# A change to a kernel

A Trainium2 kernel in Tile. Each change is traced through the code before it is run; then its result is given, and at the end why.

## The inputs

From the reference program:

~~~python
D_MODEL = 1024
BATCH = 1
SEQ = 4096
DEPTH = 1
DEC_BATCH = 1
DEC_SEQ = 32
PAST_LEN = 1024
CHUNK = 64
D_MIX = 2 * D_MODEL
SSD_WIDTH = D_MODEL
SSD_HEAD_DIM = 64
SSD_HEADS = SSD_WIDTH // SSD_HEAD_DIM
SSD_GROUPS = 2
SSD_STATE = 128
SSD_CONV_W = 4
SSD_CHUNK = CHUNK
CONV_DIM = SSD_WIDTH + 2 * SSD_GROUPS * SSD_STATE
GMLP_WIDTH = D_MIX - SSD_WIDTH
GMLP_GROUPS = 8
GMLP_GROUP_DIM = GMLP_WIDTH // GMLP_GROUPS
GMLP_CHUNK = 128
D_IN_PROJ = SSD_WIDTH + CONV_DIM + SSD_HEADS + 3 * GMLP_WIDTH
EPS = 1e-6
kernel_name = "hybrid_ssd_gmlp_stream_step"
_drawn_inputs = setup_inputs
def setup_inputs(seed: int = 0) -> dict:
    key = jax.random.key(seed)
    ks = jax.random.split(key, 24)
    f32 = jnp.float32
    nrm = lambda k, s: jax.random.normal(k, s, dtype=f32)
    dt0 = jnp.exp(jax.random.uniform(ks[10], (DEPTH, SSD_HEADS), dtype=f32,
                                     minval=np.log(1e-3), maxval=np.log(1e-1)))
    return {
        "x_prompt": nrm(ks[0], (BATCH, SEQ, D_MODEL)),
        "x_sample": nrm(ks[1], (DEC_BATCH, DEC_SEQ, D_MODEL)),
        "state_conv": nrm(ks[2], (DEPTH, DEC_BATCH, SSD_CONV_W - 1, CONV_DIM)),
        "state_ssm": 0.1 * nrm(ks[3], (DEPTH, DEC_BATCH, SSD_HEADS, SSD_HEAD_DIM, SSD_STATE)),
        "c_prompt": nrm(ks[4], (BATCH, D_MODEL)),
        "c_sample": nrm(ks[5], (DEC_BATCH, D_MODEL)),
        "w_ada": 0.3 * D_MODEL ** -0.5 * nrm(ks[6], (DEPTH, D_MODEL, 3 * D_MODEL)),
        "b_ada": 0.01 * nrm(ks[7], (DEPTH, 3 * D_MODEL)),
        "g_pre": 1.0 + 0.1 * nrm(ks[8], (DEPTH, D_MODEL)),
        "g_post": 1.0 + 0.1 * nrm(ks[9], (DEPTH, D_MODEL)),
        "w_in": D_MODEL ** -0.5 * nrm(ks[11], (DEPTH, D_MODEL, D_IN_PROJ)),
        "conv_w": SSD_CONV_W ** -0.5 * nrm(ks[12], (DEPTH, SSD_CONV_W, CONV_DIM)),
        "conv_b": 0.01 * nrm(ks[13], (DEPTH, CONV_DIM)),
        "dt_bias": dt0 + jnp.log(-jnp.expm1(-dt0)),
        "a_log": jnp.log(jax.random.uniform(ks[14], (DEPTH, SSD_HEADS), dtype=f32, minval=1.0, maxval=16.0)),
        "d_skip": 1.0 + 0.1 * nrm(ks[15], (DEPTH, SSD_HEADS)),
        "g_v": 1.0 + 0.1 * nrm(ks[16], (DEPTH, GMLP_WIDTH)),
        "beta_v": 0.01 * nrm(ks[17], (DEPTH, GMLP_WIDTH)),
        "w_s": GMLP_CHUNK ** -0.5 * nrm(ks[18], (DEPTH, GMLP_GROUPS, GMLP_CHUNK, GMLP_CHUNK)),
        "b_s": 1.0 + 0.1 * nrm(ks[19], (DEPTH, GMLP_GROUPS, GMLP_CHUNK)),
        "w_out": D_MIX ** -0.5 * nrm(ks[20], (DEPTH, D_MIX, D_MODEL)),
    }
def setup_inputs(seed=0):
    import zlib
    import numpy as np
    out = dict(_drawn_inputs(seed))
    spreads = {}
    factors = {'g_post': 3.05, 'conv_b': 2.952, 'd_skip': 8.0, 'beta_v': 5.798, 'b_s': 4.925}
    for name, (base, spread) in spreads.items():
        noise = np.random.default_rng([zlib.crc32(name.encode()), seed]).standard_normal(out[name].shape)
        drawn = base * np.exp(spread * noise) if base else spread * noise
        out[name] = __import__('jax').numpy.asarray(drawn.astype(out[name].dtype))
    for name, factor in factors.items():
        out[name] = (out[name] * factor).astype(out[name].dtype)
    return out
~~~

## The kernel

This version passes the check below. Parts that the changes do not touch are left out, as marked.

~~~python
import itertools
import math
from contextlib import ExitStack
import concourse.bass as bass
import concourse.tile as tile
from concourse import mybir
from concourse._compat import with_exitstack
from concourse.masks import make_identity
F32 = mybir.dt.float32
F16 = mybir.dt.float16
BF16 = mybir.dt.bfloat16
I32 = mybir.dt.int32
# ... lines 13 to 15 left out
P = 128
DM = 1024
KT = DM // P
HD = 64
NH = 16
EPS = 1e-6
B23 = float(2 ** 23)
# ... lines 23 to 30 stand in the diff
    def __init__(self, name, idx, x, y, T, Q):
        self.name, self.idx, self.x, self.y, self.T, self.Q = name, idx, x, y, T, Q
        self.nch = T // Q
@with_exitstack
def hybrid_step_kernel(ctx: ExitStack, tc: tile.TileContext, io: dict, out: list):
    nc = tc.nc
    (y_p, y_s, conv_p, ssm_p, conv_s, ssm_s, v_s_out) = out
    x_p = io["x_prompt"][0]
    x_s = io["x_sample"][0]
    w_in = io["w_in"][0]
    w_out = io["w_out"][0]
    w_ada = io["w_ada"][0]
    SEQ = x_p.shape[0]
    T = 512
    NB = SEQ // T
    SB = min(3, NB - 1)
    TS = x_s.shape[0]
    const = ctx.enter_context(tc.tile_pool(name="const", bufs=1))
    wk = ctx.enter_context(tc.tile_pool(name="wk", bufs=1))
    psp = ctx.enter_context(tc.tile_pool(name="psp", bufs=8, space=bass.MemoryType.PSUM))
    dram = ctx.enter_context(tc.tile_pool(name="dram", bufs=1, space=bass.MemoryType.DRAM))
    def psum(name="ps"):
        return psp.tile([P, 512], F32, tag="ps", name=name)
    def big(name):
        return wk.tile([P, DM], F32, tag="big", name=name, bufs=7)
    def wslot(shape, dt, name):
        return wk.tile(shape, dt, tag="w", name=name, bufs=5)
    def tmp2(st, name):
        return wk.tile([P, st.T], F32, tag="t2" + st.name, name=name, bufs=4 if st is prompt else 2)
    def small(shape, name, dt=F32, bufs=2):
        return wk.tile(shape, dt, tag="sm_" + name, name=name, bufs=bufs)
    pend = []
    clk = [0, 0]
    def later(lag, fn, *args):
        if lag == 0:
            fn(*args)
            return
        clk[1] += 1
        pend.append((clk[0] + lag, clk[1], fn, args))
# ... lines 70 to 77 left out
    def drain():
        while pend:
            tick()
    def newton(dst, t, yi, a):
        nc.vector.tensor_single_scalar(yi, t.bitcast(I32), 1, op=ALU.logical_shift_right)
        nc.vector.tensor_scalar(yi, yi, -1.0, RSQRT_MAGIC, op0=ALU.mult, op1=ALU.add)
        y = yi.bitcast(F32)
        for it in range(3):
            nc.vector.tensor_mul(a, y, y)
            nc.vector.tensor_mul(a, a, t)
            nc.vector.tensor_scalar(a, a, -0.5, 1.5, op0=ALU.mult, op1=ALU.add)
            nc.vector.tensor_mul(dst if it == 2 else y, y, a)
    def pow2_of_ssq(ss, shape, tag, s_out, inv_out=None):
        h = small(shape, tag + "_h", I32, bufs=1)
        nc.vector.tensor_scalar_max(h.bitcast(F32), ss, 2.0 ** -60)
        nc.vector.tensor_single_scalar(h, h, 24, op=ALU.logical_shift_right)
        nc.vector.tensor_scalar(s_out.bitcast(I32), h, -B23, 204.0 * B23, op0=ALU.mult, op1=ALU.add)
        if inv_out is not None:
            nc.vector.tensor_scalar(inv_out.bitcast(I32), h, B23, 50.0 * B23, op0=ALU.mult, op1=ALU.add)
    ident = const.tile([P, P], F32, name="ident")
# ... lines 98 to 103 stand in the diff
    nc.gpsimd.affine_select(tri, ones, pattern=[[1, P]], compare_op=ALU.is_ge, fill=0.0,
                            base=0, channel_multiplier=-1)
# ... lines 106 to 153 stand in the diff
        later(lag, phase_a_norm, st, ssq, then)
    def phase_a_norm(st, ssq, then):
        t = small([P, st.nch], "rs_t" + st.name)
        nc.vector.tensor_scalar(t[0:st.Q], ssq[0:st.Q], 1.0 / DM, EPS, op0=ALU.mult, op1=ALU.add)
        r = small([P, st.nch], "rs_r" + st.name)
        rs = r[0:st.Q]
        yi = small([P, st.nch], "rs_y" + st.name, I32)[0:st.Q]
        a = small([P, st.nch], "rs_a" + st.name)[0:st.Q]
        newton(rs, t[0:st.Q], yi, a)
        for c in range(st.nch):
            xt = st.nxt[c][0:st.Q]
            nc.vector.tensor_scalar(xt, xt, rs[:, c:c + 1], None, op0=ALU.mult)
        if then is not None:
            then()
    def phase_a_tail(st, lags=None):
        hT = wk.tile([P, 2, KT, st.T], F16, tag="hT" + st.name, name="hT" + st.name,
                     bufs=2 if st is prompt else 1)
        st.hN = hT
        for kt in range(KT):
            if lags is None:
                phase_a_kt(st, hT, st.nxt, kt)
# ... lines 175 to 203 stand in the diff
                                   op0=ALU.add, op1=ALU.mult)
    bnd = const.tile([P, 2, KT], F32, name="bnd")
    bnd2 = const.tile([P, 2, KT], F32, name="bnd2")
    nc.vector.tensor_scalar(bnd, gcol, math.sqrt(DM), None, op0=ALU.mult)
    nc.vector.tensor_single_scalar(bnd.bitcast(I32), bnd.bitcast(I32), 0x7FFFFFFF, op=ALU.bitwise_and)
    nc.vector.tensor_single_scalar(bnd2.bitcast(I32), scol.bitcast(I32), 0x7FFFFFFF, op=ALU.bitwise_and)
    nc.vector.tensor_tensor(bnd, bnd, bnd2, op=ALU.add)
    bmx = const.tile([P, 1], F32, name="bmx")
    nc.vector.tensor_reduce(bmx, bnd, axis=AX.XY, op=ALU.max)
    ps = psum("ps_bmx")
    nc.tensor.transpose(ps[0:1, 0:P], bmx, ident)
    bm1 = const.tile([1, 1], F32, name="bm1")
    nc.vector.tensor_reduce(bm1, ps[0:1, 0:P], axis=AX.X, op=ALU.max)
    nc.vector.tensor_scalar_max(bm1, bm1, 2.0 ** -40)
    ps = psum("ps_bm1")
    nc.tensor.matmul(ps[:, 0:1], ones[0:1, :], bm1, start=True, stop=True)
    e_i = const.tile([P, 1], I32, name="e_i")
    nc.vector.tensor_copy(e_i.bitcast(F32), ps[:, 0:1])
    nc.vector.tensor_single_scalar(e_i, e_i, 23, op=ALU.logical_shift_right)
    a_sc = const.tile([P, 1], F32, name="a_sc")
    a_inv = const.tile([P, 1], F32, name="a_inv")
    nc.vector.tensor_scalar(a_sc.bitcast(I32), e_i, -B23, (127.0 + 14 + 127) * B23, op0=ALU.mult, op1=ALU.add)
# ... lines 226 to 232 stand in the diff
    offs = ([OFF_B + i * P for i in range(2)] + [OFF_C + i * P for i in range(2)] +
            [OFF_X + i * P for i in range(8)] + [OFF_Z + i * P for i in range(8)] +
            [OFF_U + i * P for i in range(8)] + [OFF_G + i * P for i in range(8)])
    w_dram = [dram.tile([P, 2 * KT * P], F16, name=f"wd{j}", tag=f"wd{j}") for j in range(NS)]
    v_dram = [dram.tile([P, 2048], F16, name=f"vd{j}", tag=f"vd{j}") for j in range(8)]
    o_dram = [dram.tile([P, 2048], F16, name=f"od{j}", tag=f"od{j}") for j in range(16)]
    w_in_v = w_in.rearrange("(kt p) n -> p kt n", p=P)
    def ssq_total(cols_ap, n, tag):
        ps = psum("ps_ssq")
        for i in range(n):
            nc.tensor.matmul(ps[:, 0:1], ones, cols_ap[:, i:i + 1], start=(i == 0), stop=(i == n - 1))
        return ps[:, 0:1]
    def split_w(dst_hi, dst_lo, wf, s):
        nc.scalar.activation(dst_hi, wf, AF.Identity, scale=s)
        nc.vector.scalar_tensor_tensor(dst_lo, wf, s, dst_hi, op0=ALU.mult, op1=ALU.subtract)
    def wtile(j, first):
        wt = wslot([P, 2, KT, P], F16, "wt")
        if not first:
            nc.sync.dma_start(out=wt.rearrange("p a k c -> p (a k c)"), in_=w_dram[j])
            return wt
        wf = wslot([P, KT, P], F32, "wf")
        nc.sync.dma_start(out=wf, in_=w_in_v[:, :, offs[j]:offs[j] + P])
        ss = small([P, 1], "wss")
        nc.scalar.activation(wt[:, 0].bitcast(BF16), wf, AF.Square, accum_out=ss)
        s = small([P, 1], "wsc")
        pow2_of_ssq(ssq_total(ss, 1, "w"), [P, 1], "wp", s, scw[:, j:j + 1])
        nc.vector.tensor_scalar(scw[:, j:j + 1], scw[:, j:j + 1], a_inv, None, op0=ALU.mult)
        split_w(wt[:, 0], wt[:, 1], wf, s)
        nc.gpsimd.dma_start(out=w_dram[j], in_=wt.rearrange("p a k c -> p (a k c)"))
        return wt
    wdt = const.tile([P, KT, 2 * NH], F16, name="wdt")
    sc_dt = const.tile([P, 1], F32, name="sc_dt")
    wdf = big("wdf")[:, 0:KT * NH].rearrange("p (k h) -> p k h", h=NH)
    nc.sync.dma_start(out=wdf, in_=w_in_v[:, :, OFF_DT:OFF_DT + NH])
    ss = small([P, 1], "wss")
    wdj = tmp2(prompt, "junk").bitcast(BF16)[:, 0:KT * NH]
    nc.scalar.activation(wdj, wdf.rearrange("p k h -> p (k h)"), AF.Square, accum_out=ss)
    s = small([P, 1], "wsc")
# ... lines 271 to 287 stand in the diff
            nc.sync.dma_start(out=wt.rearrange("p a k c -> p (a k c)"), in_=d[idx])
            return wt
        wf = wslot([P, 2, 512], F32, "wf")
        nc.sync.dma_start(out=wf, in_=src)
# ... lines 292 to 299 stand in the diff
            n = 0
            for kt in range(KT):
                for a, b in ((0, 0), (0, 1), (1, 0)):
                    nc.tensor.matmul(ps[:, 0:st.T], wt[:, a, kt, :], st.h[:, b, kt, :],
                                     start=(n == 0), stop=(n == 3 * KT - 1))
                    n += 1
            res.append(ps[:, 0:st.T])
        return res
    def conv(st, ps, ct, j, dst):
        Ts = st.T
        xp = wk.tile([P, Ts + 3], F32, tag="xp" + st.name, name="xp", bufs=2)
        nc.vector.tensor_copy(xp[:, 0:3], st.halo[:, :, ct])
        nc.scalar.activation(xp[:, 3:Ts + 3], ps, AF.Identity, scale=scw[:, j:j + 1])
        nc.vector.tensor_copy(st.halo[:, :, ct], xp[:, Ts:Ts + 3])
        def w(k):
            return cols[:, R_CW + k * 12 + ct:R_CW + k * 12 + ct + 1]
        nc.vector.tensor_scalar(dst, xp[:, 0:Ts], w(0), cols[:, R_CB + ct:R_CB + ct + 1],
                                op0=ALU.mult, op1=ALU.add)
        for k in range(1, 4):
            nc.vector.scalar_tensor_tensor(dst, xp[:, k:k + Ts], w(k), dst, op0=ALU.mult, op1=ALU.add)
        nc.scalar.activation(dst, dst, AF.Silu)
    def dt_stage(st):
        Q, n = st.Q, st.nch
        nm = st.name
        ps = psum("ps_dt")
# ... lines 325 to 349 left out
        st.dt = t3("dt", bufs=2)
        nc.vector.scalar_tensor_tensor(st.dt, p, 2.0, t, op0=ALU.mult, op1=ALU.add)
# ... lines 352 to 354 left out
        Q, n, nm = st.Q, st.nch, st.name
        def t3(name, dt=F32, bufs=1):
            return small([P, n, NH], name + nm, dt, bufs)[0:Q]
        ps = psum("ps_ac")
# ... lines 359 to 361 left out
        st.ac = t3("ac", bufs=2)
        nc.vector.tensor_copy(st.ac.rearrange("q c h -> q (c h)"), ps[0:Q, 0:n * NH])
        st.dc = small([P, n, NH], "dc" + nm)
        nc.scalar.activation(st.dc.rearrange("q c h -> q (c h)"), ps[:, 256:256 + n * NH], AF.Exp)
        st.de = t3("de", bufs=2)
# ... lines 367 to 376 left out
        Q, n, nm = st.Q, st.nch, st.name
        ps = psum("ps_a3").bitcast(BF16)
        for c in range(n):
            nc.tensor.transpose(ps[0:48, c * Q:(c + 1) * Q], a3[:, c, :], identb[0:Q, 0:Q])
        st.acT = small([48, st.T], "acT" + nm, BF16)
        nc.vector.tensor_copy(st.acT, ps[0:48, 0:st.T])
    def b_stage(st, g, ps):
# ... lines 384 to 386 left out
        conv(st, ps, 8 + g, T_B + g, bT)
        st.bT.append(bT)
    def c_stage(st, g, ps):
        cT = wk.tile([P, st.T], F32, tag="cT" + st.name, name="cT", bufs=2)
        conv(st, ps, 10 + g, T_C + g, cT)
        st.cT.append(cT)
        later(1, bc_stage, st, g)
    def bc_stage(st, g):
        Q, n, Ts, nm = st.Q, st.nch, st.T, st.name
        bT, cT = st.bT[g], st.cT[g]
        ps = psum("ps_bt")
        for c in range(n):
            nc.tensor.transpose(ps[0:Q, c * P:(c + 1) * P], bT[:, c * Q:(c + 1) * Q], ident)
        bt = wk.tile([P, n, P], F32, tag="bt" + nm, name="bt", bufs=2)
        nc.scalar.activation(bt[0:Q].rearrange("q c m -> q (c m)"), ps[0:Q, 0:n * P], AF.Copy)
        st.bt.append(bt)
        ps = psum("ps_cb")
        for c in range(n):
            sl = slice(c * Q, (c + 1) * Q)
            nc.tensor.matmul(ps[0:Q, sl], bT[:, sl], cT[:, sl], start=True, stop=True)
        cb = wk.tile([P, n, Q], F32, tag="cb" + nm, name="cb", bufs=2)
# ... lines 408 to 414 stand in the diff
        for half in range(2):
# ... lines 416 to 423 stand in the diff
                        for i, (a, b) in enumerate(((0, 0), (0, 1), (1, 0))):
                            for c in range(st.nch):
                                nc.tensor.matmul(ps[st][c][0:st.Q], st.h[:, a, kt, c * st.Q:(c + 1) * st.Q],
                                                 wt[:, kk, b, :], start=(kt == 0 and i == 0),
                                                 stop=(kt == KT - 1 and i == 2))
                if k2 < KT // 2 - 1:
                    tick()
            for st in active:
                for c in range(st.nch):
                    nc.scalar.activation(st.v[c][0:st.Q, half * 512:half * 512 + 512], ps[st][c][0:st.Q],
                                         AF.Identity, scale=sc_v[0:st.Q])
            tick()
        for st in active:
            Q, n = st.Q, st.nch
            mv = small([P, n, 2], "mv" + st.name)
            for c in range(n):
                bn = small([P, 2, 6], "bn" + st.name)
                for half in range(2):
                    nc.vector.bn_stats(bn[0:Q, half, :], st.v[c][0:Q, half * 512:half * 512 + 512])
                nc.vector.bn_aggr(mv[0:Q, c, :], bn[0:Q])
            t = small([P, n], "vt" + st.name)[0:Q]
            r = small([P, n], "vr" + st.name)[0:Q]
            yi = small([P, n], "vy" + st.name, I32)[0:Q]
            a = small([P, n], "va" + st.name)[0:Q]
            nc.vector.tensor_scalar(t, mv[0:Q, :, 1], EPS, None, op0=ALU.add)
            newton(r, t, yi, a)
            for c in range(n):
                nc.vector.tensor_scalar(st.v[c][0:Q], st.v[c][0:Q], mv[0:Q, c, 0:1], r[:, c:c + 1],
                                        op0=ALU.subtract, op1=ALU.mult)
    def new_mix(st):
        return wk.tile([P, st.T], F32, tag="mix" + st.name, name="mix", bufs=18 if st is prompt else 16)
# ... lines 455 to 462 left out
        st.mix[k] = m
# ... lines 464 to 473 left out
        nc.scalar.activation(w.zs, ps_z, AF.Silu, scale=scw[:, T_Z + j:T_Z + j + 1])
    def pair_xt(st, j, w):
        Q, n, Ts, nm = st.Q, st.nch, st.T, st.name
        g = j // 4
        ps = psum("ps_xt")
# ... lines 479 to 483 left out
        for dst, src, f, eng in ((w.xdt, ps[0:Q, 0:n * P].rearrange("q (c m) -> q c m", c=n), st.dt, nc.vector),
                                 (w.xde, w.xdt, st.de, nc.gpsimd)):
# ... lines 486 to 503 left out
    def pair_state(st, j, w):
# ... lines 505 to 510 left out
        H = st.H[:, j * P:(j + 1) * P]
        w.hc = wk.tile([P, n, P], F32, tag="hc" + nm, name="hc", bufs=1)
        nc.vector.tensor_copy(w.hc[:, 0, :], H)
        for c in range(n):
            nh = w.hc[:, c + 1, :] if c < n - 1 else H
            for hh in range(2):
                hsl = slice(hh * HD, (hh + 1) * HD)
# ... lines 518 to 522 left out
    def pair_y(st, j, w):
        Q, n, Ts = st.Q, st.nch, st.T
# ... lines 525 to 542 left out
        nc.scalar.activation(m, ps_g, AF.Silu, scale=scw[:, T_G + g:T_G + g + 1])
        return m
    def group_u(st, g, ps_u, m):
        Q, n, Ts, nm = st.Q, st.nch, st.T, st.name
        nc.vector.scalar_tensor_tensor(m, ps_u, scw[:, T_U + g:T_U + g + 1], m, op0=ALU.mult, op1=ALU.mult)
        ps = psum("ps_sp")
# ... lines 549 to 559 left out
    def finalize_mix(st):
        Ts, nm, Q, n = st.T, st.name, st.Q, st.nch
        ps = psum("ps_ms")
        nc.tensor.matmul(ps[:, 0:Ts], ones, st.acc, start=True, stop=True)
        sb = tmp2(st, "sb")
        nc.vector.tensor_scalar_max(sb, ps[:, 0:Ts], 2.0 ** -60)
        sbi = sb.bitcast(I32)
        nc.vector.tensor_single_scalar(sbi, sbi, 24, op=ALU.logical_shift_right)
        nc.vector.tensor_scalar(sbi, sbi, -B23, 204.0 * B23, op0=ALU.mult, op1=ALU.add)
        later(2, mix_eps, st, sb)
        st.msplit = []
        for i in range(16):
            later(i // 2, mix_split, st, i, st.mix[i], sb)
    def mix_split(st, i, m, sb):
        t = tmp2(st, "ms")
        nc.vector.tensor_tensor(t, m, sb, op=ALU.mult)
        sp = m.bitcast(F16).rearrange("p (a t) -> p a t", a=2)
        nc.scalar.activation(sp[:, 0, :], t, AF.Copy)
        eng = nc.gpsimd if i % 2 else nc.vector
        eng.tensor_tensor(sp[:, 1, :], t, sp[:, 0, :], op=ALU.subtract)
        st.msplit.append(sp)
    def mix_eps(st, sb):
        Q, n, nm = st.Q, st.nch, st.name
        ps = psum("ps_c")
# ... lines 584 to 590 stand in the diff
        for st in active:
            st.o = [big("o") for _ in range(st.nch)]
            st.os = small([P, st.nch, 2], "os" + st.name)
        ps = {}
        for half in range(2):
# ... lines 596 to 603 stand in the diff
                        for i, (a, b) in enumerate(((0, 0), (0, 1), (1, 0))):
                            for c in range(st.nch):
                                nc.tensor.matmul(ps[st][c][0:st.Q], st.msplit[kt][:, a, c * st.Q:(c + 1) * st.Q],
                                                 wt[:, kk, b, :], start=(kt == 0 and i == 0),
                                                 stop=(kt == 15 and i == 2))
                if k2 < 7:
                    yield
            for st in active:
                for c in range(st.nch):
                    osl = st.o[c][0:st.Q, half * 512:half * 512 + 512]
                    nc.scalar.activation(osl, ps[st][c][0:st.Q], AF.Square,
                                         accum_out=st.os[0:st.Q, c, half:half + 1])
                    nc.scalar.activation(osl, ps[st][c][0:st.Q], AF.Copy)
            if half == 0:
                yield
        for st in active:
            Q, n, nm = st.Q, st.nch, st.name
            if st is sample:
                st.gp = big("gp_s")
                nc.sync.dma_start(out=st.gp[0:TS], in_=gp_dram[1:2, :].to_broadcast([TS, DM]))
# ... lines 624 to 637 left out
    def finish(st, conv_out, ssm_out):
        hk = small([P, 36], "hk")
        nc.vector.tensor_copy(hk, st.halo.rearrange("p k c -> p (k c)"))
        ps = psum("ps_f")
        nc.tensor.transpose(ps[0:36, 0:P], hk, ident)
        hr = small([36, P], "hr", bufs=1)
        nc.vector.tensor_copy(hr, ps[0:36, 0:P])
        nc.gpsimd.dma_start(out=conv_out.rearrange("k (c p) -> (k c) p", p=P), in_=hr)
        so = big("so")
        for hb in range(2):
            ps = psum("ps_f")
            for i in range(4):
                j = hb * 4 + i
                nc.tensor.transpose(ps[:, i * P:(i + 1) * P], st.H[:, j * P:(j + 1) * P], ident)
            nc.vector.tensor_copy(so[:, hb * 512:(hb + 1) * 512], ps)
        nc.gpsimd.dma_start(out=ssm_out.rearrange("(j h) p n -> (h p) j n", h=2),
                            in_=so.rearrange("q (j n) -> q j n", n=P))
    prompt.H = const.tile([P, DM], F32, name="Hp")
    nc.gpsimd.memset(prompt.H, 0.0)
    prompt.halo = const.tile([P, 3, 12], F32, name="halo_p")
    nc.gpsimd.memset(prompt.halo, 0.0)
    gp_dram = dram.tile([2, DM], F32, name="gp_dram")
# ... lines 660 to 696 stand in the diff
        phase_a_tail(st)
        st.halo = const.tile([P, 3, 12], F32, name="halo_s")
        hr = small([36, P], "hr", bufs=1)
        nc.sync.dma_start(out=hr, in_=io["state_conv"][0, 0].rearrange("k (c p) -> (k c) p", p=P))
        ps = psum("ps_h")
        nc.tensor.transpose(ps[:, 0:36], hr, ident[0:36, 0:36])
        nc.vector.tensor_copy(st.halo.rearrange("p k c -> p (k c)"), ps[:, 0:36])
        st.H = big("Hs")
        so = big("so")
        nc.sync.dma_start(out=so.rearrange("q (j n) -> q j n", n=P),
                          in_=io["state_ssm"][0, 0].rearrange("(j h) p n -> (h p) j n", h=2))
        for hb in range(2):
            ps = psum("ps_h")
            for i in range(4):
                j = hb * 4 + i
                nc.tensor.transpose(ps[:, i * P:(i + 1) * P], so[:, j * P:(j + 1) * P], ident)
            nc.vector.tensor_copy(st.H[:, hb * 512:(hb + 1) * 512], ps)
    def v_output():
        gv, bv = wslot([P, DM], F32, "gv"), wslot([P, DM], F32, "bv")
        nc.sync.dma_start(out=gv[0:TS], in_=io["g_v"].to_broadcast([TS, DM]))
        nc.sync.dma_start(out=bv[0:TS], in_=io["beta_v"].to_broadcast([TS, DM]))
# ... lines 718 to 724 stand in the diff
    for b in range(NB):
        first = b == 0
        active = [prompt]
        prompt.h = prompt.hN
        if b == SB:
            sample.h = sample.hN
            active.append(sample)
        if b + 1 < NB:
            phase_a_load(prompt, (b + 1) * T, 7 if b else 3, lambda: phase_a_tail(prompt, [1 + k for k in range(KT)]))
        for st in active:
            dt_stage(st)
        outs = out_proj(prev, b == 1) if prev is not None else iter(())
# ... lines 737 to 748 stand in the diff
            if i in (1, 2):
# ... lines 750 to 761 stand in the diff
            st.mix = {}
# ... lines 763 to 775 stand in the diff
        if b == SB:
# ... lines 777 to 788 stand in the diff
    seq, dec = shapes["x_prompt"][1], shapes["x_sample"][1]
    return [(1, seq, DM), (1, dec, DM), (1, 1, 3, 1536), (1, 1, NH, HD, P), (1, 1, 3, 1536),
            (1, 1, NH, HD, P), (1, 1, dec, DM)]
def kernel(**inputs):
    import numpy as _np
    import concourse.bacc as _bacc
    from concourse.bass_utils import run_bass_kernel_spmd as _run
    nc = _bacc.Bacc("TRN2", target_bir_lowering=False, num_devices=1)
    arrays, io, outs = {}, {}, []
    for name in _INS:
        a = _np.ascontiguousarray(inputs[name])
        arrays[f"in_{name}_dram"] = a
        io[name] = nc.dram_tensor(f"in_{name}_dram", a.shape, mybir.dt.from_np(a.dtype), kind="ExternalInput").ap()
    shapes = _outs({k: inputs[k].shape for k in _INS})
    for i, shape in enumerate(shapes):
        outs.append(nc.dram_tensor(f"out_{i}_dram", shape, F32, kind="ExternalOutput").ap())
    with tile.TileContext(nc) as tc:
        hybrid_step_kernel(tc, io, outs)
    r = _run(nc, [arrays], core_ids=[0])
    return tuple(r.results[0][f"out_{i}_dram"] for i in range(len(shapes)))
~~~

## The check

Each version is built for the chip and then run in the instruction-level simulator with its race detector on. The run must end, and the outputs must be finite and agree with the reference within bounds. A version can fail by a data race, a semaphore race, a deadlock, NaN or inf, wrong values, a read of memory that it has not written, or a refusal by the build. The simulator fills memory that was never written with NaN and refuses most reads of bytes that still belong to an earlier tile. Tile gives a tile its slot at its first write; tiles of one tag take their slots in the order in which the code first writes them, while other ready work may be reordered; a deadlock over slots is found when the kernel is built. The race detector takes semaphore waits and drains, with what follows from them, as order. Queue order serves between TensorE's matmuls and transposes, except in the row-tile case below; on another engine it does not order a compute instruction's write after an earlier compute instruction's read, whatever the distance. It also counts as data races, when nothing orders them, two engines on one PSUM bank and 32-partition quadrant, reads included; two matmuls from different row tiles of one tiling mode into one bank and quadrant; and two Pool instructions in which different Q7 cores both read or both write the same 16 partitions, the cores being counted from each operand's start partition. A wait on an engine's compute instruction covers its earlier compute instructions. Most reads of SBUF or PSUM bytes last written under another tensor's name are refused, padding included.

## Change 1, to the kernel above

~~~diff
--- before.py
+++ after.py
@@ -23,8 +23,7 @@
 RSQRT_MAGIC = float(0x5F3759DF)
 OFF_Z, OFF_X, OFF_B, OFF_C, OFF_DT = 0, 1024, 2048, 2304, 2560
 OFF_U, OFF_V, OFF_G = 2576, 3600, 4624
-R_SH, R_SC, R_GP, R_CW, R_CB, R_BV, R_GV, R_D, R_C = 0, 8, 16, 24, 72, 84, 92, 100, 108
-R_N = 124
+R_SH, R_SC, R_GP, R_CW, R_CB, R_BV, R_GV, R_D = 0, 8, 16, 24, 72, 84, 92, 100
 class Work:
     pass
 class Stream:
@@ -98,6 +97,14 @@
     make_identity(nc, ident)
     identb = const.tile([P, P], BF16, name="identb")
     nc.vector.tensor_copy(identb, ident)
+    ld = nc.sync.dma_start
+    crow = small([16, P], "crow", bufs=1)
+    ld(out=crow[0:8], in_=io["c_prompt"][0].rearrange("(r c) -> r c", c=P))
+    ld(out=crow[8:16], in_=io["c_sample"][0].rearrange("(r c) -> r c", c=P))
+    ps = psum("ps_rows")
+    nc.tensor.transpose(ps[:, 0:16], crow, ident[0:16, 0:16])
+    sc_c = const.tile([P, KT, 2], F32, name="sc_c")
+    nc.scalar.activation(sc_c.rearrange("p k s -> p s k"), ps[:, 0:16].rearrange("p (s k) -> p s k", s=2), AF.Silu)
     ones = const.tile([P, P], F32, name="ones")
     nc.vector.memset(ones, 1.0)
     tri = const.tile([P, P], F32, name="tri")
@@ -106,48 +113,17 @@
     selc = const.tile([48, NH], BF16, name="selc")
     nc.vector.tensor_tensor(selc, ident[0:48, 0:16], ident[0:48, 16:32], op=ALU.add)
     nc.vector.tensor_tensor(selc, selc, ident[0:48, 32:48], op=ALU.add)
-    rows = big("rows")[:, 0:P]
-    nc.vector.memset(rows, 0.0)
-    b_ada = io["b_ada"][0].rearrange("(r c) -> r c", c=P)
-    ld = nc.sync.dma_start
-    ld(out=rows[R_C:R_C + 8], in_=io["c_prompt"][0].rearrange("(r c) -> r c", c=P))
-    ld(out=rows[R_C + 8:R_C + 16], in_=io["c_sample"][0].rearrange("(r c) -> r c", c=P))
-    ld(out=rows[R_SH:R_SH + 16], in_=b_ada[0:16])
-    ld(out=rows[R_GP:R_GP + 8], in_=io["g_pre"][0].rearrange("(r c) -> r c", c=P))
-    ld(out=rows[R_CW:R_CW + 48], in_=io["conv_w"][0].rearrange("k (r c) -> (k r) c", c=P))
-    ld(out=rows[R_CB:R_CB + 12], in_=io["conv_b"][0].rearrange("(r c) -> r c", c=P))
-    ld(out=rows[R_BV:R_BV + 8], in_=io["beta_v"][0].rearrange("(r c) -> r c", c=P))
-    ld(out=rows[R_GV:R_GV + 8], in_=io["g_v"][0].rearrange("(r c) -> r c", c=P))
-    dsk = small([NH // 2, 2], "dsk", bufs=1)
-    ld(out=dsk, in_=io["d_skip"][0].rearrange("(j h) -> j h", h=2))
-    drow = small([NH // 2, P], "drow", bufs=1)
-    nc.vector.tensor_copy(drow.rearrange("j (h p) -> j h p", h=2),
-                          dsk.unsqueeze(2).to_broadcast([NH // 2, 2, HD]))
-    ld(out=rows[R_D:R_D + 8], in_=drow)
-    ps = psum("ps_rows")
-    nc.tensor.transpose(ps[:, 0:P], rows, ident)
-    cols = const.tile([P, P], F32, name="cols")
-    nc.vector.tensor_copy(cols, ps[:, 0:P])
-    dtb = const.tile([P, NH], F32, name="dtb")
-    ld(out=dtb, in_=io["dt_bias"].to_broadcast([P, NH]))
-    a_bc = const.tile([P, NH], F32, name="a_bc")
-    ld(out=a_bc, in_=io["a_log"].to_broadcast([P, NH]))
-    nc.scalar.activation(a_bc, a_bc, AF.Exp)
-    nc.vector.tensor_scalar_mul(a_bc, a_bc, -1.0)
-    sc_c = const.tile([P, KT, 2], F32, name="sc_c")
-    nc.scalar.activation(sc_c.rearrange("p k s -> p s k"),
-                         cols[:, R_C:R_C + 16].rearrange("p (s k) -> p s k", s=2), AF.Silu)
     prompt = Stream("p", 0, x_p, y_p[0], T, P)
     sample = Stream("s", 1, x_s, y_s[0], TS, TS)
-    def load_x(st, r0, n, name):
+    def load_x(st, r0, n, name, queue=nc.sync):
         t = big(name)
-        nc.sync.dma_start(out=t[0:n], in_=st.x[r0:r0 + n, :])
+        queue.dma_start(out=t[0:n], in_=st.x[r0:r0 + n, :])
         return t
-    def phase_a_load(st, t0, lag=0, then=None):
+    def phase_a_load(st, t0, lag=0, then=None, queue=nc.sync):
         st.nxt = []
         ssq = small([P, st.nch], "ssq" + st.name)
         for c in range(st.nch):
-            xt = load_x(st, t0 + c * st.Q, st.Q, "xa")
+            xt = load_x(st, t0 + c * st.Q, st.Q, "xa", queue)
             junk = tmp2(prompt, "junk").bitcast(BF16)
             nc.scalar.activation(junk[0:st.Q], xt[0:st.Q], AF.Square, accum_out=ssq[0:st.Q, c:c + 1])
             st.nxt.append(xt)
@@ -175,29 +151,71 @@
             else:
                 later(lags[kt], phase_a_kt, st, hT, st.nxt, kt)
     def phase_a_kt(st, hT, nxt, kt):
-        Q, Ts = st.Q, st.T
+        phase_a_split(st, hT, phase_a_transpose(st, nxt, kt), kt)
+    def phase_a_transpose(st, nxt, kt):
+        Q = st.Q
         ps = psum("ps_xT")
         for c in range(st.nch):
             nc.tensor.transpose(ps[:, c * Q:(c + 1) * Q], nxt[c][0:Q, kt * P:(kt + 1) * P], ident[0:Q, 0:Q])
+        return ps
+    def phase_a_split(st, hT, ps, kt):
         full = tmp2(st, "full")
-        nc.vector.tensor_scalar(full, ps[:, 0:Ts], gcol[:, st.idx, kt:kt + 1],
+        nc.vector.tensor_scalar(full, ps[:, 0:st.T], gcol[:, st.idx, kt:kt + 1],
                                 scol[:, st.idx, kt:kt + 1], op0=ALU.mult, op1=ALU.add)
         nc.scalar.activation(hT[:, 0, kt, :], full, AF.Copy)
         nc.gpsimd.tensor_tensor(hT[:, 1, kt, :], full, hT[:, 0, kt, :], op=ALU.subtract)
-    phase_a_load(prompt, 0)
-    def mod_cols(part, ps):
-        for kt in range(KT):
-            wa = wslot([P, DM], F32, "wa")
-            nc.sync.dma_start(out=wa, in_=w_ada[kt * P:(kt + 1) * P, part * DM:(part + 1) * DM])
-            for ct in range(KT):
-                nc.tensor.matmul(ps[:, ct * 2:ct * 2 + 2], wa[:, ct * P:(ct + 1) * P], sc_c[:, kt, :],
-                                 start=(kt == 0 and ct == 0), stop=(kt == KT - 1 and ct == KT - 1))
+    def mod_rows(part, kts, pg, wget):
+        for kt in kts:
+            wa = wget(kt)
+            for half in range(2):
+                nc.tensor.matmul(pg[half][0:2], sc_c[:, kt, :], wa[:, half * 512:(half + 1) * 512],
+                                 start=(kt == 0), stop=(kt == KT - 1))
+    def load_wa(part, kt):
+        wa = wslot([P, DM], F32, "wa")
+        nc.sync.dma_start(out=wa, in_=w_ada[kt * P:(kt + 1) * P, part * DM:(part + 1) * DM])
+        return wa
+    phase_a_load(prompt, 0, queue=nc.gpsimd)
+    ps_x0 = [phase_a_transpose(prompt, prompt.nxt, kt) for kt in range(3)]
+    mrow = [big("mrow") for _ in range(2)]
+    for part in range(2):
+        pg = [psum("ps_mod") for _ in range(2)]
+        mod_rows(part, range(KT), pg, lambda kt: load_wa(part, kt))
+        for half in range(2):
+            nc.vector.tensor_copy(mrow[part][0:2, half * 512:(half + 1) * 512], pg[half][0:2])
+    rows = big("rows")[:, 0:P]
+    nc.vector.memset(rows, 0.0)
+    b_ada = io["b_ada"][0].rearrange("(r c) -> r c", c=P)
+    ld(out=rows[R_SH:R_SH + 16], in_=b_ada[0:16])
+    ld(out=rows[R_GP:R_GP + 8], in_=io["g_pre"][0].rearrange("(r c) -> r c", c=P))
+    ld(out=rows[R_CW:R_CW + 48], in_=io["conv_w"][0].rearrange("k (r c) -> (k r) c", c=P))
+    ld(out=rows[R_CB:R_CB + 12], in_=io["conv_b"][0].rearrange("(r c) -> r c", c=P))
+    ld(out=rows[R_BV:R_BV + 8], in_=io["beta_v"][0].rearrange("(r c) -> r c", c=P))
+    ld(out=rows[R_GV:R_GV + 8], in_=io["g_v"][0].rearrange("(r c) -> r c", c=P))
+    dsk = small([NH // 2, 2], "dsk", bufs=1)
+    ld(out=dsk, in_=io["d_skip"][0].rearrange("(j h) -> j h", h=2))
+    drow = small([NH // 2, P], "drow", bufs=1)
+    nc.vector.tensor_copy(drow.rearrange("j (h p) -> j h p", h=2),
+                          dsk.unsqueeze(2).to_broadcast([NH // 2, 2, HD]))
+    ld(out=rows[R_D:R_D + 8], in_=drow)
+    ps = psum("ps_rows")
+    nc.tensor.transpose(ps[:, 0:P], rows, ident)
+    cols = const.tile([P, P], F32, name="cols")
+    nc.vector.tensor_copy(cols, ps[:, 0:P])
+    dtb = const.tile([P, NH], F32, name="dtb")
+    ld(out=dtb, in_=io["dt_bias"].to_broadcast([P, NH]))
+    a_bc = const.tile([P, NH], F32, name="a_bc")
+    ld(out=a_bc, in_=io["a_log"].to_broadcast([P, NH]))
+    nc.scalar.activation(a_bc, a_bc, AF.Exp)
+    nc.vector.tensor_scalar_mul(a_bc, a_bc, -1.0)
     gcol = const.tile([P, 2, KT], F32, name="gcol")
     scol = const.tile([P, 2, KT], F32, name="scol")
+    ps = psum("ps_modT")
+    for part in range(2):
+        for ct in range(KT):
+            c0 = part * 2 * KT + ct * 2
+            nc.tensor.transpose(ps[:, c0:c0 + 2], mrow[part][0:2, ct * P:(ct + 1) * P], ident[0:2, 0:2])
     for part, dst, row in ((0, scol, R_SH), (1, gcol, R_SC)):
-        ps = psum("ps_mod")
-        mod_cols(part, ps)
-        nc.vector.tensor_tensor(dst, ps[:, 0:2 * KT].rearrange("p (c s) -> p s c", s=2),
+        nc.vector.tensor_tensor(dst, ps[:, part * 2 * KT:(part + 1) * 2 * KT].rearrange("p (c s) -> p s c", s=2),
                                 cols[:, row:row + KT].unsqueeze(1).to_broadcast([P, 2, KT]), op=ALU.add)
     nc.vector.scalar_tensor_tensor(gcol, gcol, 1.0,
                                    cols[:, R_GP:R_GP + KT].unsqueeze(1).to_broadcast([P, 2, KT]),
@@ -226,7 +244,10 @@
     nc.vector.tensor_scalar(a_inv.bitcast(I32), e_i, B23, -14.0 * B23, op0=ALU.mult, op1=ALU.add)
     nc.vector.tensor_scalar(gcol, gcol, a_sc, None, op0=ALU.mult)
     nc.vector.tensor_scalar(scol, scol, a_sc, None, op0=ALU.mult)
-    phase_a_tail(prompt)
+    prompt.hN = wk.tile([P, 2, KT, T], F16, tag="hTp", name="hTp", bufs=2)
+    for kt in range(KT):
+        ps = ps_x0[kt] if kt < 3 else phase_a_transpose(prompt, prompt.nxt, kt)
+        phase_a_split(prompt, prompt.hN, ps, kt)
     NS = 36
     scw = const.tile([P, NS], F32, name="scw")
     T_B, T_C, T_X, T_Z, T_U, T_G = 0, 2, 4, 12, 20, 28
@@ -271,17 +292,22 @@
     pow2_of_ssq(ssq_total(ss, 1, "d"), [P, 1], "wp", s, sc_dt)
     nc.vector.tensor_scalar(sc_dt, sc_dt, a_inv, None, op0=ALU.mult)
     split_w(wdt[:, :, 0:NH], wdt[:, :, NH:2 * NH], wdf, s)
-    def global_scale(src, n, name):
-        ss = const.tile([P, n], F32, name=name + "_ss")
-        for i in range(n):
+    class Scale:
+        def __init__(self, src, n, name):
+            self.src, self.n, self.name = src, n, name
+            self.ss = const.tile([P, n], F32, name=name + "_ss")
+            self.s = const.tile([P, 1], F32, name=name + "_s")
+            self.inv = const.tile([P, 1], F32, name=name + "_i")
+        def load(self, i):
             wf = wslot([P, DM], F32, "wf")
-            nc.sync.dma_start(out=wf, in_=src(i))
-            junk = tmp2(prompt, "junk").bitcast(BF16)
-            nc.scalar.activation(junk, wf, AF.Square, accum_out=ss[:, i:i + 1])
-        s = const.tile([P, 1], F32, name=name + "_s")
-        inv = const.tile([P, 1], F32, name=name + "_i")
-        pow2_of_ssq(ssq_total(ss, n, name), [P, 1], "wp", s, inv)
-        return s, inv
+            nc.sync.dma_start(out=wf, in_=self.src[i * P:(i + 1) * P, :])
+            nc.scalar.activation(tmp2(prompt, "junk").bitcast(BF16), wf, AF.Square, accum_out=self.ss[:, i:i + 1])
+        def total(self):
+            pow2_of_ssq(ssq_total(self.ss, self.n, self.name), [P, 1], "wp", self.s, self.inv)
+    vscale = Scale(w_in[:, OFF_V:OFF_V + DM], KT, "gv")
+    oscale = Scale(w_out, 16, "go")
+    sc_v = const.tile([P, 1], F32, name="sc_v")
+    w_out_v = w_out.rearrange("(kt p) n -> p kt n", p=P)
     def mtile(d, idx, src, s, first):
         wt = wslot([P, 2, 2, 512], F16, "wm")
         if not first:
@@ -292,8 +318,41 @@
         split_w(wt[:, :, 0], wt[:, :, 1], wf, s)
         nc.gpsimd.dma_start(out=d[idx], in_=wt.rearrange("p a k c -> p (a k c)"))
         return wt
-    def proj(j, active, first):
-        wt = wtile(j, first)
+    def v_tile(half, k2, first):
+        c0 = OFF_V + half * 512
+        return mtile(v_dram, half * 4 + k2, w_in_v[:, 2 * k2:2 * k2 + 2, c0:c0 + 512], vscale.s, first)
+    def o_tile(half, k2, first):
+        return mtile(o_dram, half * 8 + k2, w_out_v[:, 2 * k2:2 * k2 + 2, half * 512:half * 512 + 512],
+                     oscale.s, first)
+    PG_ORDER = [("p", 0)] + [t for k in range(7) for t in (("p", k + 1), ("g", k))] + [("g", 7)]
+    order, ready = [], []
+    def plan():
+        def out(first, k):
+            if first and k < KT:
+                order.append((load_wa, (2, k)))
+            order.append((o_tile, (k // 8, k % 8, first)))
+        for b in range(NB):
+            first = b == 0
+            for i, j in enumerate((T_B, T_C, T_B + 1, T_C + 1)):
+                order.append((wtile, (j, first)))
+                if b > 0:
+                    for k in ((), (0, 1), (2, 3), range(4, 16))[i]:
+                        out(b == 1, k)
+            for k in range(8):
+                order.append((v_tile, (k // 4, k % 4, first)))
+            for kind, i in PG_ORDER:
+                for j in ((T_X + i, T_Z + i) if kind == "p" else (T_G + i, T_U + i)):
+                    order.append((wtile, (j, first)))
+        for k in range(16):
+            out(NB == 1, k)
+    def wget():
+        ahead = 2 if clk[0] < 44 else 3
+        while order and len(ready) <= ahead:
+            fn, args = order.pop(0)
+            ready.append(fn(*args))
+        return ready.pop(0)
+    def proj(active):
+        wt = wget()
         res = []
         for st in active:
             ps = psum("ps_proj")
@@ -408,7 +467,7 @@
         nc.vector.tensor_tensor(cb[0:Q], ps[0:Q, 0:Ts].rearrange("q (c l) -> q c l", l=Q),
                                 tri[0:Q, 0:Q].unsqueeze(1).to_broadcast([Q, n, Q]), op=ALU.mult)
         st.cb.append(cb)
-    def v_stage(active, first):
+    def v_stage(active):
         ps = {}
         for st in active:
             st.v = [big("v") for _ in range(st.nch)]
@@ -416,8 +475,7 @@
             for st in active:
                 ps[st] = [psum("ps_v") for _ in range(st.nch)]
             for k2 in range(KT // 2):
-                src = w_in_v[:, 2 * k2:2 * k2 + 2, OFF_V + half * 512:OFF_V + half * 512 + 512]
-                wt = mtile(v_dram, half * 4 + k2, src, s_v, first)
+                wt = wget()
                 for kk in range(2):
                     kt = 2 * k2 + kk
                     for st in active:
@@ -584,7 +642,7 @@
         for c in range(n):
             nc.tensor.matmul(ps[0:Q, c:c + 1], sb[0:1, c * Q:(c + 1) * Q], ones[0:1, 0:1], start=True, stop=True)
         st.c2 = small([P, n], "c2" + nm)[0:Q]
-        nc.vector.tensor_scalar(st.c2, ps[0:Q, 0:n], s_o[0:Q], None, op0=ALU.mult)
+        nc.vector.tensor_scalar(st.c2, ps[0:Q, 0:n], oscale.s[0:Q], None, op0=ALU.mult)
         nc.vector.tensor_mul(st.c2, st.c2, st.c2)
         nc.vector.tensor_scalar(st.c2, st.c2, EPS, None, op0=ALU.mult)
     def out_proj(active, first):
@@ -596,8 +654,9 @@
             for st in active:
                 ps[st] = [psum("ps_out") for _ in range(st.nch)]
             for k2 in range(8):
-                src = w_out.rearrange("(kt p) n -> p kt n", p=P)[:, 2 * k2:2 * k2 + 2, half * 512:half * 512 + 512]
-                wt = mtile(o_dram, half * 8 + k2, src, s_o, first)
+                if first and half == 0:
+                    gate_step(k2)
+                wt = wget()
                 for kk in range(2):
                     kt = 2 * k2 + kk
                     for st in active:
@@ -660,37 +719,42 @@
     gp_p = const.tile([P, DM], F32, name="gp_p")
     wsT = const.tile([P, KT, P], F32, name="wsT")
     r_sp = const.tile([P, KT, P], F32, name="r_sp")
-    def late_constants():
+    gate_ps = []
+    def gate_step(kt):
+        if kt == 0:
+            gate_ps.extend(psum("ps_gate") for _ in range(2))
+        mod_rows(2, [kt], gate_ps, lambda _: wget())
+        if kt < KT - 1:
+            return
         gr = wslot([P, DM], F32, "gr")
         ba = wslot([P, DM], F32, "ba")
         gpo = wslot([P, DM], F32, "gpo")
         nc.sync.dma_start(out=ba[0:2], in_=io["b_ada"][:, 2 * DM:3 * DM].to_broadcast([2, DM]))
         nc.sync.dma_start(out=gpo[0:2], in_=io["g_post"].to_broadcast([2, DM]))
-        pg = [psum("ps_gate") for _ in range(2)]
-        for kt in range(KT):
-            wa = wslot([P, DM], F32, "wa")
-            nc.sync.dma_start(out=wa, in_=w_ada[kt * P:(kt + 1) * P, 2 * DM:3 * DM])
-            for half in range(2):
-                nc.tensor.matmul(pg[half][0:2], sc_c[:, kt, :], wa[:, half * 512:(half + 1) * 512],
-                                 start=(kt == 0), stop=(kt == KT - 1))
         for half in range(2):
             hsl = slice(half * 512, (half + 1) * 512)
-            nc.vector.tensor_tensor(gr[0:2, hsl], pg[half][0:2], ba[0:2, hsl], op=ALU.add)
+            nc.vector.tensor_tensor(gr[0:2, hsl], gate_ps[half][0:2], ba[0:2, hsl], op=ALU.add)
         nc.vector.tensor_mul(gr[0:2], gr[0:2], gpo[0:2])
         nc.gpsimd.dma_start(out=gp_dram, in_=gr[0:2])
-        nc.sync.dma_start(out=gp_p, in_=gp_dram[0:1, :].to_broadcast([P, DM]))
+        nc.gpsimd.dma_start(out=gp_p, in_=gp_dram[0:1, :].to_broadcast([P, DM]))
         prompt.gp = gp_p
-        ws = wslot([P, KT, P], F32, "ws")
-        nc.sync.dma_start(out=ws, in_=io["w_s"][0].rearrange("g t s -> t g s"))
-        bs = wslot([P, DM], F32, "bs")
-        nc.sync.dma_start(out=bs, in_=io["b_s"].rearrange("o g t -> o (g t)").to_broadcast([P, DM]))
-        for g in range(KT):
+    def spatial_weights():
+        ws = big("ws").rearrange("p (g s) -> p g s", s=P)
+        nc.gpsimd.dma_start(out=ws, in_=io["w_s"][0].rearrange("g t s -> t g s"))
+        bs = big("bs")
+        nc.gpsimd.dma_start(out=bs, in_=io["b_s"].rearrange("o g t -> o (g t)").to_broadcast([P, DM]))
+        later(3, spatial_products, ws, bs)
+    def spatial_products(ws, bs):
+        for g0 in range(0, KT, 2):
             ps = psum("ps_ws")
-            nc.tensor.transpose(ps[:, 0:P], ws[:, g, :], ident)
-            nc.vector.tensor_tensor(wsT[:, g, :], ps[:, 0:P], tri, op=ALU.mult)
-            nc.tensor.matmul(ps[:, P:2 * P], ones, wsT[:, g, :], start=True, stop=True)
-            nc.vector.scalar_tensor_tensor(r_sp[:, g, :], ps[:, P:2 * P], cols[:, R_BV + g:R_BV + g + 1],
-                                           bs[:, g * P:(g + 1) * P], op0=ALU.mult, op1=ALU.add)
+            for g in (g0, g0 + 1):
+                c0 = (g - g0) * 2 * P
+                nc.tensor.transpose(ps[:, c0:c0 + P], ws[:, g, :], ident)
+                nc.vector.tensor_tensor(wsT[:, g, :], ps[:, c0:c0 + P], tri, op=ALU.mult)
+                nc.tensor.matmul(ps[:, c0 + P:c0 + 2 * P], ones, wsT[:, g, :], start=True, stop=True)
+                nc.vector.scalar_tensor_tensor(r_sp[:, g, :], ps[:, c0 + P:c0 + 2 * P],
+                                               cols[:, R_BV + g:R_BV + g + 1], bs[:, g * P:(g + 1) * P],
+                                               op0=ALU.mult, op1=ALU.add)
     def start_sample():
         st = sample
         phase_a_load(st, 0)
@@ -718,7 +782,7 @@
         nc.vector.tensor_mul(gv[0:TS], gv[0:TS], sample.v[0][0:TS])
         nc.vector.tensor_tensor(gv[0:TS], gv[0:TS], bv[0:TS], op=ALU.add)
         nc.gpsimd.dma_start(out=v_s_out[0, 0], in_=gv[0:TS])
-    s_v = sc_v = s_o = None
+    plan()
     prev = None
     if SB == 0:
         start_sample()
@@ -737,12 +801,17 @@
         def out_steps(n):
             for _ in itertools.islice(outs, n):
                 tick()
-        for i, (off, g, fn) in enumerate(((T_B, 0, b_stage), (T_C, 0, c_stage),
-                                          (T_B, 1, b_stage), (T_C, 1, c_stage))):
-            res = proj(off + g, active, first)
+        for i, (g, fn) in enumerate(((0, b_stage), (0, c_stage), (1, b_stage), (1, c_stage))):
+            res = proj(active)
             for si, st in enumerate(active):
                 fn(st, g, res[si])
+            if first and i == 0:
+                for k in range(KT):
+                    vscale.load(k)
             tick()
+            if first and i == 1:
+                vscale.total()
+                nc.vector.tensor_mul(sc_v, vscale.inv, a_inv)
             if i == 0 and prev is not None:
                 for st in prev:
                     finalize_mix(st)
@@ -750,12 +819,8 @@
                 out_steps(2)
         out_steps(16)
         if first:
-            s_v, inv = global_scale(lambda i: w_in[i * P:(i + 1) * P, OFF_V:OFF_V + DM], KT, "gv")
-            sc_v = const.tile([P, 1], F32, name="sc_v")
-            nc.vector.tensor_mul(sc_v, inv, a_inv)
-        v_stage(active, first)
-        if first:
-            late_constants()
+            spatial_weights()
+        v_stage(active)
         if b == SB:
             v_output()
         for st in active:
@@ -763,13 +828,15 @@
             st.t0o = b * T if st is prompt else 0
         if b + 1 == SB:
             later(22, start_sample)
-        for kind, i in [("p", 0)] + [t for k in range(7) for t in (("p", k + 1), ("g", k))] + [("g", 7)]:
-            if first and (kind, i) == ("p", 7):
-                s_o, _ = global_scale(lambda i: w_out[i * P:(i + 1) * P, :], 16, "go")
-            res = proj((T_X if kind == "p" else T_G) + i, active, first)
+        if first:
+            for k in range(16):
+                later(k + 1, oscale.load, k)
+            later(19, oscale.total)
+        for kind, i in PG_ORDER:
+            res = proj(active)
             ws = [(pair_x if kind == "p" else group_g)(st, i, res[si]) for si, st in enumerate(active)]
             tick()
-            res = proj((T_Z if kind == "p" else T_U) + i, active, first)
+            res = proj(active)
             for si, st in enumerate(active):
                 (pair_z if kind == "p" else group_u)(st, i, res[si], ws[si])
             tick()
@@ -777,12 +844,12 @@
             finish(sample, conv_s[0, 0], ssm_s[0, 0])
         prev = active
     drain()
+    finish(prompt, conv_p[0, 0], ssm_p[0, 0])
     for st in prev:
         finalize_mix(st)
     tick()
     for _ in out_proj(prev, NB == 1):
         tick()
-    finish(prompt, conv_p[0, 0], ssm_p[0, 0])
 _INS = ["x_prompt", "x_sample", "state_conv", "state_ssm", "c_prompt", "c_sample", "w_ada", "b_ada", "g_pre",
         "g_post", "w_in", "conv_w", "conv_b", "dt_bias", "a_log", "d_skip", "g_v", "beta_v", "w_s", "b_s", "w_out"]
 def _outs(shapes):
~~~

### Trace

1. Hunks in order.
 - `R_C` and `R_N` go.
 - `crow` ([16,P], 512 B per partition) and `sc_c` come first.
 - The `rows`/`cols` block moves down; `phase_a_load` takes a `queue`.
 - `phase_a_kt` is split in two; `mod_rows` and `mrow` (two `big` tiles) replace `mod_cols`; three `ps_x0` banks are held across them.
 - `global_scale` becomes class `Scale`, with the `const` tiles `gv_*`, `go_*` and `sc_v`.
 - `plan`/`wget` prefetch weights in tag "w" (5 slots).
 - `gate_step` spreads the gate over eight output steps; `spatial_weights` uses `big` (7 slots).
 - The block loop is rewired, and `finish(prompt)` moves before the final `finalize_mix`.

2. Does `crow` reach `sc_c` fully written? Two loads fill rows 0..7 and 8..15. The transpose takes 16 rows against `ident[0:16, 0:16]` and writes `ps[:, 0:16]`. Column s*8+k maps to `sc_c[:, k, s]`. `ident` is made before it. The operands are one PSUM read by ScalarE and one SBUF write, both legal. Closed.

3. Are the modulation shapes right? `mod_rows` uses stationary `sc_c[:, kt, :]` [128,2] and moving [128,512], so the output is 2x512 fp32, exactly one 2 KiB bank. `start` holds at kt=0 only and `stop` at kt=7; each half has its own bank, so neither group clears the other's bits. The copies fill `mrow[part][0:2]`, all 1024 columns. The transposes read [2,128] and write `ps[:, c0:c0+2]`, c0 running 0,2,..,14 for part 0 and 16..30 for part 1. The adds read `part*16:(part+1)*16` as `(c s)`, which agrees. Every such transpose starts at partition 0, so there is one row tile. The Trainium skill's PSUM page says a first matmul clears bits and not data, so the earlier columns survive.

4. Startup slots. `big`: four `xa`, two `mrow`, `rows` make 7; `wdf` is the eighth and waits for an `xa`. An `xa` frees after transposes kt=0..7; in the tag's first-write order kt=3..7 come after `ps_bm1`, whose matmul needs `gcol`, which needs `mrow`, `rows` and `cols`. None needs `wdf`. PSUM: 3 `ps_x0` + 2 + 2 `ps_mod` + 1 `ps_rows` is 8, and the `ps_mod` banks free after their copies. No cycle. `rows` is memset before its loads, and rows 108..127 stay zero. The closures read `gcol`/`scol` only after both are assigned.

5. Does `wget` return the tile that each caller expects? In block 0, `plan` gives B0, C0, B1, C1, eight v tiles, then pairs by `PG_ORDER`; the four `proj` calls, two halves of four, and X,Z or G,U match. In block 1 the order is B0; C0, then k=0,1; B1, then k=2,3; C1, then k=4..15. The generator advances one k2 per `next`, with `out_steps(2)` at i=1 and i=2 and 16 at the end (12 remain). For k<8 `load_wa` precedes `o_tile`, as `gate_step(k2)` precedes `wt = wget()`. The last block's sixteen outputs are planned after the loop, with NB=8, so `first` is False. Aligned.

6. Is `vscale.s` written before a prefetched `v_tile` reads it? `ahead` is 2. At i=0 the list fills to B0,C0,B1; at i=1 C1 joins; at i=2 v0 joins. `vscale.total()` is issued at i=1 after the tick, and all eight loads at i=0. The margin is exact but sufficient. `sc_v` is written there too.

7. And `oscale.s`? Block 0 ticks: 4, then 8 in `v_stage`, so the loads run at clocks 13..28 and the total at 31. The last fetches of block 0 reach only B0 and C0 of block 1, and o0 comes later. `mix_eps` reads it in block 1 at the earliest. Written in time.

8. Tag "w" in steady state. With `ahead` 3 (clock 44 on, exactly block 1), three tiles stay ready, and a first-pass load adds `wf` and `wt`: 5, once the previous tile's already emitted matmuls end. `v_output` adds `gv` and `bv` to three ready: 5.

9. `gate_step(7)` is tighter: the list fills to wa7, o7, o8, o9 and pops wa7. `ba` and `gpo` take the last two slots, and `gr` would be the sixth. Does that lock? `gr` needs o7's slot. The o7 matmuls stand later in the code, but read `msplit[14..15]`, o7 itself and `ps_out` banks first written at k2=0; none depends on `gr`. The next tile of the tag, o10, comes after `gr`, and popping o7 needs nothing from o10's data. Since other ready work may be moved ahead, the PE can run o7 and free the slot. It closes on that reordering.

10. PSUM meanwhile: 2 `gate_ps` and 4 `ps_out` are held, leaving 2. Block 1 has one stream; `proj`, `bc_stage` (`ps_bt` then `ps_cb`) and `ps_xT` each take one bank and empty it into SBUF. The mix work of block 0 precedes `finalize_mix`. The second half's `ps_out` needs the first half evacuated, independent of `gr`. No cycle in the printed lines.

11. `big` in block 0: four `xa` of block 1, `ws`, `bs`, then `v[0]`: 7. `spatial_products` runs at clock 4+3=7, before the first `v` writes, freeing two for `v[1]` and `v[2]`. `v[3]` needs an `xa`, released after `phase_a_kt` 7 at clock 11. That transpose is emitted later, yet needs no `v`; PSUM then holds one old `ps_v`, four new and one `ps_xT`, 6 of 8. Resolved by reordering.

12. `spatial_products` banks: two groups share a bank at columns 0..255 and 256..511. PE writes and VectorE reads alternate in it; Tile's same-bank tracking puts waits between them. Each matmul is a single start/stop group, so cleared bits cost nothing. `wsT` and `r_sp` are emitted at clock 7, before `group_u` after clock 12.

13. Gate path: `gp_dram` is written and then read into `gp_p` on the same queue; the skill's DMA page says a queue does not order them, but the DRAM tile's tracked dependency supplies the wait. `prompt.gp` is set before the tail of that `out_proj`.

14. `finish(prompt)` follows `drain()`, so `H` and `halo` are final; it shares nothing with `mix`. Space grows by about 512 B. Any use of `s_o` in left-out lines cannot be seen.

15. Nothing found leads to failure. The riskiest new access is the first write of `gr` with three prefetched tiles held; it is closed by the o7 matmuls not depending on `gr`. The forecast is a pass, with a slot deadlock at build as the leftover risk.

Verdict before the run: it passes the check (chance of passing: 80 in 100).

### Result

The version passed the check.

## Why change 1 passed

A near version read memory that it had not written, or went out of bounds:

~~~text
RuntimeError: Attempt to read data for sbuf tensor gv_s_423 (id: 77) accessed memory that's uninitialized
~~~

From that version to this one:

~~~diff
--- before.py
+++ after.py
@@ -325,5 +325,4 @@
         return mtile(o_dram, half * 8 + k2, w_out_v[:, 2 * k2:2 * k2 + 2, half * 512:half * 512 + 512],
                      oscale.s, first)
-    AHEAD = 3
     PG_ORDER = [("p", 0)] + [t for k in range(7) for t in (("p", k + 1), ("g", k))] + [("g", 7)]
     order, ready = [], []
@@ -348,5 +347,6 @@
             out(NB == 1, k)
     def wget():
-        while order and len(ready) <= AHEAD:
+        ahead = 2 if clk[0] < 44 else 3
+        while order and len(ready) <= ahead:
             fn, args = order.pop(0)
             ready.append(fn(*args))
~~~

The easiest place to break is prefetch against a scale that is still to be computed: `v_tile` passes `vscale.s` to `split_w`, while `vscale.total()` is called only after `proj` and `tick()` at i=1 of the first block.

With `ahead = 2 if clk[0] < 44 else 3`, the fetch at i=0 fills three entries (B0, C0, B1) and pops B0. At i=1 C1 joins and C0 is popped, so v0 is first built at i=2, after the total.

With `AHEAD = 3` the first fetch takes B0, C0, B1, C1, and the second takes v0 at i=1, before `vscale.total()`. Its `split_w` then reads `vscale.s` unwritten; the message names that tensor, `gv_s_423`. Likely the reader is the `scale=s` activation, since the message names no instruction. No dependency can help: in code order the write comes after the read.

Block 0 makes 4+8+32 = 44 ticks (the body of `tick` is left out), so depth 3 begins with block 1. By then `oscale.total`, due at clock 31, has run, and the first `o_tile` is fetched after it. The deciding rule, that a tile must be written in code order before its reader, comes from the code, the check and the message.

On a chip. No chip run of this version is shown, and a pass in the simulator leaves that open.

The trace in hindsight. No step that bears on the outcome is false. Step 4 goes too far where `wdf` "waits for an `xa`": slots come from a free pool, and the last reads of `rows` and `mrow` come before the last transposes of an `xa`, so `wdf` can take one of their slots; its finding of no cycle stands. Step 6 decided it: it found the exact margin between `vscale.total` at i=1 and v0 at i=2, and the near version shows what one more tile of prefetch costs. Step 7's recount holds too: loads at clocks 13 to 28, total at 31. Steps 7, 8, 11 and 12 count ticks whose body is left out. Steps 9 and 11 rest on work being moved ahead of a waiting `gr` or `v[3]`; the pass shows that no slot deadlock arose, not by which order. The closing step ranked `gr` as riskiest, though the near run failed at the margin of step 6. The pass also settles the doubt over `s_o` in left-out lines.

To carry over. When weight tiles are prefetched through a queue, run the queue by hand at the first fetches and check that each tile's scale is written in code order before the fetch that builds the tile, not before the use.
